# A change to a kernel

A Trainium2 kernel in raw Bass. Each change is traced through the code before it is run; then its result is given, and at the end why.

## The inputs

From the reference program:

~~~python
D_MODEL = 1024
BATCH = 1
SEQ = 4096
DEPTH = 1
CHUNK = 64
D_MIX = D_MODEL
SB_HEADS = 8
SB_HEAD_DIM = 64
SB_WIDTH = SB_HEADS * SB_HEAD_DIM
LRU_WIDTH = D_MIX - SB_WIDTH
LRU_BLOCKS = 8
LRU_BLOCK_W = LRU_WIDTH // LRU_BLOCKS
CONV_W = 4
RG_C = 8.0
Q_BLOCK = 128
N_GROUPS = 4
EXPERTS_PER_GROUP = 8
N_EXPERTS = N_GROUPS * EXPERTS_PER_GROUP
TOP_K_FINE = 2
D_EXPERT = 512
EPS = 1e-6
IN_COLS = 3 * SB_WIDTH + 2 * LRU_WIDTH
kernel_name = "hymba_stickbreak_rglru_hiermoe"
_drawn_inputs = setup_inputs
def setup_inputs(seed: int = 0) -> dict:
    key = jax.random.key(seed)
    ks = jax.random.split(key, 24)
    f32 = jnp.float32
    nrm = lambda k, shp, fan: jax.random.normal(k, shp, f32) * (fan ** -0.5)
    u_dec = jax.random.uniform(ks[10], (LRU_WIDTH,), f32, 0.9, 0.999)
    a0 = u_dec ** (1.0 / RG_C)
    lam = jnp.log(a0) - jnp.log1p(-a0)
    return {
        "x": jax.random.normal(ks[0], (BATCH, SEQ, D_MODEL), f32),
        "norm1_g": 1.0 + 0.05 * jax.random.normal(ks[1], (D_MODEL,), f32),
        "w_in": nrm(ks[2], (D_MODEL, IN_COLS), D_MODEL),
        "conv_w": nrm(ks[3], (CONV_W, LRU_WIDTH), CONV_W),
        "conv_b": 0.02 * jax.random.normal(ks[4], (LRU_WIDTH,), f32),
        "w_rgate": nrm(ks[5], (LRU_BLOCKS, LRU_BLOCK_W, LRU_BLOCK_W), LRU_BLOCK_W),
        "b_rgate": 0.02 * jax.random.normal(ks[6], (LRU_WIDTH,), f32),
        "w_igate": nrm(ks[7], (LRU_BLOCKS, LRU_BLOCK_W, LRU_BLOCK_W), LRU_BLOCK_W),
        "b_igate": 0.02 * jax.random.normal(ks[8], (LRU_WIDTH,), f32),
        "lam": lam,
        "sb_norm_g": 1.0 + 0.05 * jax.random.normal(ks[9], (SB_WIDTH,), f32),
        "lru_norm_g": 1.0 + 0.05 * jax.random.normal(ks[11], (LRU_WIDTH,), f32),
        "w_out": nrm(ks[12], (D_MIX, D_MODEL), D_MIX),
        "norm2_g": 1.0 + 0.05 * jax.random.normal(ks[13], (D_MODEL,), f32),
        "w_group": nrm(ks[14], (D_MODEL, N_GROUPS), D_MODEL),
        "b_group": 0.01 * jax.random.normal(ks[15], (N_GROUPS,), f32),
        "w_fine": nrm(ks[16], (D_MODEL, N_EXPERTS), D_MODEL),
        "b_fine": 0.01 * jax.random.normal(ks[17], (N_EXPERTS,), f32),
        "w_e_gate": nrm(ks[18], (N_EXPERTS, D_MODEL, D_EXPERT), D_MODEL),
        "w_e_up": nrm(ks[19], (N_EXPERTS, D_MODEL, D_EXPERT), D_MODEL),
        "w_e_down": nrm(ks[20], (N_EXPERTS, D_EXPERT, D_MODEL), D_EXPERT),
        "final_g": 1.0 + 0.05 * jax.random.normal(ks[21], (D_MODEL,), f32),
    }
def setup_inputs(seed=0):
    import zlib
    import numpy as np
    out = dict(_drawn_inputs(seed))
    spreads = {}
    factors = {'b_rgate': 6.326, 'b_igate': 5.089, 'b_group': 58.7, 'b_fine': 5.428}
    for name, (base, spread) in spreads.items():
        noise = np.random.default_rng([zlib.crc32(name.encode()), seed]).standard_normal(out[name].shape)
        drawn = base * np.exp(spread * noise) if base else spread * noise
        out[name] = __import__('jax').numpy.asarray(drawn.astype(out[name].dtype))
    for name, factor in factors.items():
        out[name] = (out[name] * factor).astype(out[name].dtype)
    return out
~~~

## The kernel

This version passes the check below. Parts that the changes do not touch are left out, as marked.

~~~python
from contextlib import ExitStack
import numpy as np
import concourse.bass as bass
from concourse import mybir
F32 = mybir.dt.float32
F32R = mybir.dt.float32r
BF16 = mybir.dt.bfloat16
I32 = mybir.dt.int32
U32 = mybir.dt.uint32
ALU = mybir.AluOpType
ACT = mybir.ActivationFunctionType
AX = mybir.AxisListType
P = 128
D = 1024
S = 4096
DC = D // P
GT = 512
NG = S // GT
TT = GT // P
NT = S // P
HD = 64
W_SB = 512
W_LRU = 512
# ... lines 24 to 29 left out
NGRP = 4
EPG = 8
NE = NGRP * EPG
DE = 512
FC = DE // P
TOPK = 2
MAX_TILES = S * TOPK // P + NE
WIDE = MAX_TILES + 2
MATRICES = 3
WM = D * DE // P
# ... lines 40 to 42 left out
VALID, LATER = S, 2 * S
ROW = 512
def alloc(nc, ctx):
    held = []
    def sem(name):
        held.append(nc.alloc_semaphore(name))
        return held[-1]
# ... lines 50 to 54 left out
    sb = lambda name, shape, dt=F32, align=32: ctx.enter_context(nc.sbuf_tensor(name, shape, dt, align_bytes=align))
    ps = lambda name, shape, dt=F32: ctx.enter_context(nc.psum_tensor(name, shape, dt))
    return sb, ps, sem
def hold(engine, k, semaphore, value):
    engine.wait_ge(semaphore, value)
    engine.sem_inc(k.passed, 1)
# ... lines 61 to 64 left out
        self.nc, self.k, self.io = nc, k, io
        self.filled, self.selected, self.loaded = sem("c_filled"), sem("c_selected"), sem("c_loaded")
# ... lines 67 to 84 left out
        k, io = self.k, self.io
# ... lines 86 to 91 left out
        for dst, src in ((k.b_router[:, 0:NGRP], io.b_group), (k.b_router[:, NGRP:], io.b_fine)):
            sp.dma_start(dst, src.unsqueeze(0).partition_broadcast(P)).then_inc(self.loaded, 16)
class NormedGroups:
    def __init__(self, nc, k, io, sb, ps, sem, tag):
        self.nc, self.k, self.io = nc, k, io
# ... lines 97 to 103 left out
        self.tr = [ps(f"{tag}tr{i}", [P, 2, TT, HD]) for i in range(2)]
# ... lines 105 to 112 left out
    def load(self, sp, G):
        for t in range(TT):
            sp.dma_start(self.x[:, t, :], self.io.x[bass.ds(G * GT + t * P, P), :]).then_inc(self.x_loaded[t], 16)
# ... lines 116 to 147 left out
    def high(self, act, G, steps=range(DC)):
# ... lines 149 to 151 left out
    def low(self, dve, G, steps=range(DC)):
# ... lines 153 to 176 left out
class RawWeights:
    def __init__(self, nc, src, cols, raw, sem, tag, depth=2):
        self.nc, self.src, self.raw, self.depth = nc, src, raw, depth
        self.arrived = [sem(f"{tag}w_arrived{i}") for i in range(depth)]
    def load(self, sp, c):
        i = c % self.depth
        sp.dma_start(self.raw[:, i, :], self.src[c * P:(c + 1) * P, :]).then_inc(self.arrived[i], 16)
class SplitWeights:
    def __init__(self, nc, src, cols, sb, sem, tag, gain=None, ahead=None):
# ... lines 186 to 189 left out
        self.raw, self.arrived, self.depth = self.source.raw, self.source.arrived, self.source.depth
        self.high_ready = sem(tag + "w_high_ready")
        self.low_ready = sem(tag + "w_low_ready")
    def load(self, sp, chunks=range(DC)):
        for c in chunks:
            if c >= self.depth:
                sp.wait_ge(self.low_ready, c - self.depth + 1)
            self.source.load(sp, c)
# ... lines 198 to 219 left out
class StoredGroups:
    def __init__(self, nc, io, hi, lo, early, banks, sem):
        self.nc, self.io, self.hi, self.lo, self.early, self.banks = nc, io, hi, lo, early, banks
# ... lines 223 to 225 left out
    def load(self, sp, G, first, last, dst_hi, dst_lo, loaded):
        for dst, src in ((dst_hi, self.io.u_hi), (dst_lo, self.io.u_lo)):
            rows = src[first * P:last * P, G * GT:(G + 1) * GT].rearrange("(c p) s -> p c s", p=P)
            sp.dma_start(f32(dst), rows).then_inc(loaded, 16)
# ... lines 230 to 250 left out
    def product(self, pe, odd, bank, weights, col, chunks, first=0, last=DC - 1):
# ... lines 252 to 265 left out
def qkv(nc, k, io, ug, const, next_weights, groups):
    with ExitStack() as outer:
        sb, ps, sem = alloc(nc, outer)
        weights = SplitWeights(nc, io.w_in[:, 0:3 * W_SB], 3 * W_SB, sb, sem, "qkv_", gain=k.g_norm1)
        with ExitStack() as ctx:
            sb, ps, sem = alloc(nc, ctx)
# ... lines 272 to 472 left out
def lru(nc, k, io, ahead, groups):
    with ExitStack() as outer:
        sb, ps, sem = alloc(nc, outer)
        weights = SplitWeights(nc, io.w_in[:, 3 * W_SB:], 2 * W_LRU, sb, sem, "lru_", gain=k.g_norm1, ahead=ahead)
# ... lines 477 to 480 left out
        with ExitStack() as ctx:
            sb, ps, sem = alloc(nc, ctx)
# ... lines 483 to 703 left out
            def dve_slope(dve):
                count = [0]
                def link(instruction):
                    count[0] += 1
                    instruction.then_inc(step, 1)
                    dve.wait_ge(step, count[0])
# ... lines 710 to 766 left out
def attention(nc, k, io, next_weights):
    units = [(G, c) for G in range(NG - 1, -1, -1) for c in range(G, -1, -1)]
    U = len(units)
    K = 4 * U
    SCORE_LEAD, TURN_LEAD = 8, 2
    scale = HD ** -0.5
    with ExitStack() as ctx:
        sb, ps, sem = alloc(nc, ctx)
# ... lines 775 to 778 left out
        later = sb("att_later", [P, GT])
# ... lines 780 to 917 left out
        def sigmoids(act, hp, step):
# ... lines 919 to 923 left out
            done = nc.scalar.activation(stay[:, step % 4, :, 0:width], z_pair[:, :, 0:width], ACT.Sigmoid, scale=-scale)
            done.then_inc(stay_ready, 1)
        def turned(act, hp, step):
# ... lines 927 to 964 left out
        def pairs_ahead(step):
            done = 8 * sum(c < G for G, c in units[:step % K // 4])
# ... lines 967 to 974 left out
        def results(dve, hp, step):
# ... lines 976 to 983 left out
            nc.vector.tensor_tensor(tiles(stage[:, bank_of(G), :]), tiles(out[bank_of(G)][:]), last_values,
                                    ALU.add).then_inc(out_copied, 1)
# ... lines 986 to 994 left out
        def _(dve):
            dve.sem_inc(stay_ready, 2)
            dve.sem_inc(scanned, 8)
            dve.sem_inc(av_done, 4)
            dve.sem_inc(out_copied, 2)
            for h in range(2):
                dve.sem_inc(rt_done[h], 12)
            dve.sem_inc(rt_copied, 1)
            nc.vector.memset(stay[:, :, :, GT:GT + 2], 1.0).then_inc(ones_set, 1)
# ... lines 1004 to 1045 stand in the diff
    with ExitStack() as outer:
        sb, ps, sem = alloc(nc, outer)
        weights = SplitWeights(nc, io.w_out, D, sb, sem, "mix_", gain=k.g_mix, ahead=raw_weights)
        with ExitStack() as ctx:
            sb, ps, sem = alloc(nc, ctx)
            RING = 4
            NR = NGRP + NE
# ... lines 1053 to 1055 left out
            raw = k.mix_raw
            hi = sb("mix_hi", [P, RING, DC, P], F32R, ROW)
            lo = sb("mix_lo", [P, RING, DC, P], F32R, ROW)
# ... lines 1059 to 1061 left out
            x = sb("mix_x", [P, RING, D])
            h = sb("mix_h", [P, RING, D])
# ... lines 1064 to 1074 stand in the diff
            sum2, rms2, rinv2 = sb("mix_sum2", [P, 1]), sb("mix_rms2", [P, 1]), sb("mix_rinv2", [P, 1])
            half_out = [[ps(f"mix_out{half}{n}", [P, GT]) for n in range(2)] for half in range(2)]
# ... lines 1077 to 1083 stand in the diff
            x_loaded = [sem(f"mix_x_loaded{i}") for i in range(RING)]
            hi_ready = sem("mix_hi_ready")
# ... lines 1086 to 1093 left out
            second_done = sem("mix_second_done")
# ... lines 1095 to 1103 left out
            logits_ready = sem("mix_logits_ready")
            stored = [sem(f"mix_stored{i}") for i in range(RING)]
# ... lines 1106 to 1113 left out
            def load(sp, G, t):
                load_mix(sp, k, io, G, t)
                load_x(sp, G, t)
# ... lines 1117 to 1126 left out
            def _(sp):
                for s in stored:
                    sp.sem_inc(s, 32)
# ... lines 1130 to 1133 left out
                sp.dma_start(g_norm2[:], io.norm2_g.unsqueeze(0).partition_broadcast(P)).then_inc(params, 16)
                with nc.allow_non_contiguous_dma(reason="router weights, once"):
                    sp.dma_start(w_router[:, :, 0:NGRP], io.w_group.rearrange("(c p) n -> p c n", p=P)).then_inc(params, 16)
                    sp.dma_start(w_router[:, :, NGRP:], io.w_fine.rearrange("(c p) n -> p c n", p=P)).then_inc(params, 16)
# ... lines 1138 to 1140 left out
                sp.dma_start(io.table.rearrange("(p a n) one -> p a (n one)", p=P, n=P),
                             k.g_dist[:].unsqueeze(1).to_broadcast([P, NE * S // (P * P), P])).then_inc(k.table_cleared, 16)
                sp_group(sp, 0, True, False)
                with sp.Fori(1, NG - 2) as G:
# ... lines 1145 to 1165 stand in the diff
                link(V.scalar_tensor_tensor(s_cand[:], s_pen[:], -2.0 * NE, along(NGRP), ALU.mult, ALU.add))
                link(V.tensor_reduce(s_first[:], s_cand[:], AX.X, ALU.min))
# ... lines 1168 to 1177 stand in the diff
                    link(V.tensor_reduce(first, s_eq[:], AX.X, ALU.min))
                    link(V.tensor_tensor(found, s_eq[:], spread(first, NE), ALU.is_equal))
# ... lines 1180 to 1187 stand in the diff
                    pool.wait_ge(sq_ready, T + 1)
                    pool.wait_ge(sums_done, T + 1)
                    pairs = sq[:, t % 2, :, :].rearrange("p (c two) s -> p c two s", two=2)
                    nc.gpsimd.tensor_tensor(sq2[:, t % 2, :, :], pairs[:, :, 0, :], pairs[:, :, 1, :], ALU.add).then_inc(sq2_ready, 1)
# ... lines 1192 to 1203 stand in the diff
                nc.gpsimd.memset(k.g_dist[:], 0.0).then_inc(cleared, 1)
                for block, rows in ((slice(0, TT), NG - 1), (slice(TT, NT - TT), 1), (slice(NT - TT, NT), 0)):
                    nc.gpsimd.iota(token_i[:, block], pattern=[[P, block.stop - block.start]], base=rows * GT,
                                   channel_multiplier=1).then_inc(tokens_made, 1)
                nc.gpsimd.memset(k.run[:], 0.0).then_inc(tokens_made, 1)
# ... lines 1209 to 1216 left out
            def pe_logits(pe, T, t):
                pe.wait_ge(u2_t_ready, T + 2)
                pe.wait_ge(logits_ready, T + 1)
# ... lines 1220 to 1229 left out
            def pe_first_tile(pe):
                pe.wait_ge(lo_ready, 1)
                for half in range(2):
                    for n in range(2):
                        pe.wait_ge((half_ready, h_ready)[half], n + 1)
                    for c in range(half * NP, half * NP + NP):
                        pe.wait_ge(weights.low_ready, c + 1)
                        for n in range(2):
# ... lines 1238 to 1241 left out
                            if c == half * NP + NP - 1:
                                end.then_inc((first_done, second_done)[half], 1)
                    if half == 0:
                        pe_sums(pe, 0, 0)
            def pe_group(pe, G, first, last):
                for t in range(RING):
# ... lines 1248 to 1253 left out
                    for half in range(2):
                        for n in range(2):
                            pe.wait_ge((half_ready, h_ready)[half], T * 2 + n + 1)
                            for c in range(half * NP, half * NP + NP):
                                for m, (a, w) in enumerate(((hi, weights.hi), (lo, weights.hi), (hi, weights.lo))):
# ... lines 1259 to 1266 stand in the diff
                                                           stop=(c == half * NP + NP - 1 and m == 2))
                            end.then_inc((first_done, second_done)[half], 1)
                        if half == 0:
                            pe_transposes(pe, T - 1, (t - 1) % RING)
# ... lines 1271 to 1284 stand in the diff
                act_hi(act, G, t)
                act_squares(act, G, t)
            def act_hi(act, G, t):
                T = G * RING + t
                act.wait_ge(raw_loaded[t], G * 16 + 16)
                act.wait_ge(second_done, T * 2 + 2)
                nc.scalar.activation(hi[:, t, :, :], raw[t], ACT.Copy).then_inc(hi_ready, 1)
            def act_squares(act, G, t):
                T = G * RING + t
                act.wait_ge(sq2_ready, T + 1)
                nc.scalar.activation(sq[:, t % 2, :, :], raw[t], ACT.Square).then_inc(sq_ready, 1)
# ... lines 1296 to 1337 left out
            def dve_group(dve, G, first, last):
                for t in range(RING):
# ... lines 1340 to 1346 left out
                    for n in range(2):
                        cols = slice(n * GT, (n + 1) * GT)
                        dve.wait_ge(first_done, T * 2 + n + 1)
                        nc.vector.scalar_tensor_tensor(h[:, t, cols], half_out[0][n][:], rinv[:, 0:1], x[:, t, cols],
                                                       ALU.mult, ALU.add).then_inc(half_ready, 1)
# ... lines 1352 to 1355 left out
                    for n in range(2):
                        cols = slice(n * GT, (n + 1) * GT)
                        dve.wait_ge(second_done, T * 2 + n + 1 + 2 * RING)
                        dve.wait_ge(half_ready, T * 2 + n + 3)
                        nc.vector.scalar_tensor_tensor(h[:, t, cols], half_out[1][n][:], rinv[:, 1:2], h[:, t, cols],
# ... lines 1361 to 1368 stand in the diff
                    dve.wait_ge(rinv2_ready, T + 2)
                    if first and t == 0:
# ... lines 1371 to 1379 stand in the diff
                                                    ALU.add).then_inc(tokens_made, 1)
                        dve.wait_ge(tokens_made, 4 + TOPK)
                        dve.wait_ge(k.table_cleared, 16)
                        dve.sem_inc(k.scattered, 1)
            @block.vector
            def _(dve):
                for s, start in ((sums_done, 2), (sq2_ready, 2), (rms_ready, 1), (rinv_ready, 1), (second_done, 2 * RING),
                                 (half_ready, 2), (h_ready, 2), (squared, 1), (rms2_ready, 1), (rinv2_ready, 1),
                                 (u2_ready, 1), (u2_t_ready, 1), (logits_done, 2), (logits_ready, 1)):
                    dve.sem_inc(s, start)
                dve.wait_ge(iota_made, 1)
                nc.vector.tensor_copy(k.iota[:], iota_i[:]).then_inc(select_step, 1)
                dve_low(dve, 0, 0)
# ... lines 1393 to 1400 stand in the diff
        self.src = [io.w_e_gate, io.w_e_up, io.w_e_down]
        self.chunks = [DC, DC, FC]
# ... lines 1403 to 1413 stand in the diff
                sp.wait_ge(self.low_ready[m], e * PIECES)
            one = self.src[m][bass.ds(e, 1)].rearrange("e (c p) n -> p (e c) n", p=P)
            sp.dma_start(self.raw[:, m, :].rearrange("p (c n) -> p c n", c=self.chunks[m]), one).then_inc(self.loaded[m], 16)
    def high(self, act, m, e):
        act.wait_ge(self.loaded[m], e * 16 + 16)
        for i in range(PIECES):
            cols = slice(i * WM // PIECES, (i + 1) * WM // PIECES)
            self.nc.scalar.activation(self.hi[:, m, cols], self.raw[:, m, cols], ACT.Copy).then_inc(self.high_ready[m], 1)
    def low(self, engine, m, e, pieces=range(PIECES)):
        for i in pieces:
            cols = slice(i * WM // PIECES, (i + 1) * WM // PIECES)
            engine.wait_ge(self.high_ready[m], e * PIECES + i + 1)
            engine.tensor_tensor(self.lo[:, m, cols], self.raw[:, m, cols], f32(self.hi[:, m, cols]),
                                 ALU.subtract).then_inc(self.low_ready[m], 1)
# ... lines 1428 to 1432 left out
def route(nc, k, io):
    with ExitStack() as ctx:
        sb, ps, sem = alloc(nc, ctx)
# ... lines 1436 to 1438 left out
        weight, later = sb("rt_weight", [P, TOPK, NT]), sb("rt_later", [P, 2, NT])
        part = sb("rt_part", [P, TOPK, NT])
        count_f, tiles_f, end_f, ones_e = (sb("rt_" + n, [P, NE]) for n in ("count_f", "tiles_f", "end_f", "ones_e"))
        count_i, tiles_i = sb("rt_count_i", [P, NE], I32), sb("rt_tiles_i", [P, NE], I32)
# ... lines 1443 to 1451 stand in the diff
        prefix_done, counted = sem("rt_prefix_done"), sem("rt_counted")
        facts_ready, tables_done, row_ready = sem("rt_facts_ready"), sem("rt_tables_done"), sem("rt_row_ready")
        codes_loaded, codes_turned = sem("rt_codes_loaded"), sem("rt_codes_turned")
        iota_ready, step, g_exp_ready, ratio_ready = sem("rt_iota_ready"), sem("rt_step"), sem("rt_g_exp_ready"), sem("rt_ratio_ready")
        by_code_ready = sem("rt_by_code_ready")
        weights = k.weights
        block = ctx.enter_context(nc.Block())
        @block.gpsimd
        def _(pool):
# ... lines 1461 to 1467 stand in the diff
            pool.indirect_dma_start(out=codes[:], out_offset=None, in_=io.table.rearrange("(r n) one -> r (n one)", n=P),
# ... lines 1469 to 1475 stand in the diff
                sp.dma_start(to[:, :, rows:rows + block.stop - block.start], k.by_code[:, :, block]).then_inc(k.weights_stored, 16)
        @block.scalar
        def _(act):
            nc.scalar.activation(g_exp[:].rearrange("p t n -> p (t n)"), k.g_dist[:], ACT.Exp).then_inc(g_exp_ready, 1)
            nc.scalar.activation(ratio[:], k.dist[:], ACT.Exp).then_inc(ratio_ready, 1)
# ... lines 1481 to 1490 stand in the diff
                last = nc.tensor.matmul(tables[0:1, i * P:(i + 1) * P], tile_facts[:, i:i + 1], k.ident[:], start=True, stop=True)
            last.then_inc(tables_done, 1)
            pe.wait_ge(codes_loaded, 16)
            nc.tensor.transpose(turned[:], codes[:], k.ident[:]).then_inc(codes_turned, 1)
        @block.vector
        def _(dve):
            count = [0]
            def link(instruction):
                count[0] += 1
                instruction.then_inc(step, 1)
                dve.wait_ge(step, count[0])
# ... lines 1502 to 1510 stand in the diff
            link(V.tensor_scalar(tiles_i[:], count_i[:], 7, None, ALU.logical_shift_right))
            link(V.tensor_copy(tiles_f[:], tiles_i[:]))
            link(V.tensor_scalar(tiles_f[:], tiles_f[:], 1.0, None, ALU.max))
            link(V.tensor_tensor_scan(end_f[:], ones_e[:], tiles_f[:], 0.0, ALU.mult, ALU.add))
# ... lines 1515 to 1539 left out
            for flag in range(2):
                link(V.tensor_tensor(part[:], weight[:], later[:, ::-1, :] if flag == 0 else later[:], ALU.mult))
                link(V.tensor_tensor(k.by_code[:, 2 * flag + 1, :], part[:, 0, :], part[:, 1, :], ALU.add))
            done(by_code_ready)
            dve.wait_ge(tables_done, 1)
# ... lines 1545 to 1563 stand in the diff
        xg = sb("ex_xg", [P, D])
# ... lines 1565 to 1575 left out
        gathered = k.x_gathered
# ... lines 1577 to 1591 left out
        def tiles(engine):
            return engine.value_load(k.tile_count[0:1, 0:1], min_val=NE, max_val=MAX_TILES)
        def expert(engine, T):
            return engine.value_load(k.tile_expert[0:1, bass.ds(T, 1)], min_val=0, max_val=NE - 1)
        def last_tile(engine, T):
            return engine.to_reg(engine.value_load(k.tile_last[0:1, bass.ds(T, 1)], min_val=0, max_val=1))
# ... lines 1598 to 1603 stand in the diff
        @block.gpsimd
        def _(pool):
            def x_index(T):
                nc.gpsimd.tensor_copy(index["x"][:], k.ids[:, 0, bass.ds(T, 1)]).then_inc(index_ready, 1)
            def gather_x():
                pool.indirect_dma_start(out=xg[:], out_offset=None, in_=io.u2,
                                        in_offset=bass.IndirectOffsetOnAxis(ap=index["x"][:], axis=0)).then_inc(gathered, 16)
            def h_index(T):
                nc.gpsimd.tensor_copy(index["h"][:], k.ids[:, 0, bass.ds(T, 1)]).then_inc(h_index_ready, 1)
            def gather_h():
                pool.indirect_dma_start(out=acc[:], out_offset=None, in_=io.h,
                                        in_offset=bass.IndirectOffsetOnAxis(ap=index["h"][:], axis=0)).then_inc(h_gathered, 16)
            def gather_weight(T):
                nc.gpsimd.tensor_copy(index["weight"][:], k.ids[:, 3, bass.ds(T, 1)]).then_inc(weight_index_ready, 1)
# ... lines 1618 to 1634 left out
                nc.gpsimd.tensor_copy(index["later"][:], k.ids[:, 2, bass.ds(T, 1)]).then_inc(out_free, 1)
            def scatter_first(T):
                for n in range(2):
                    hold(pool, k, y_ready[n], T + 2)
                nc.gpsimd.tensor_copy(index["first"][:], k.ids[:, 1, bass.ds(T, 1)]).then_inc(first_index_ready, 1)
# ... lines 1640 to 1659 left out
            gather_h()
# ... lines 1661 to 1666 stand in the diff
                middle(T)
            T = pool.value_load(k.tile_count[0:1, 1:2], min_val=NE - 2, max_val=MAX_TILES - 2)
# ... lines 1669 to 1828 left out
        def add_results(dve, T):
# ... lines 1830 to 1832 left out
            for n in range(2):
                cols = slice(n * GT, (n + 1) * GT)
                dve.wait_ge(down_done[n], T + 1)
                nc.vector.scalar_tensor_tensor(y[:, cols], down[n][:], slot_weight[:], acc[:, cols],
                                               ALU.mult, ALU.add).then_inc(y_ready[n], 1)
        def normalize_results(dve, T):
            dve.wait_ge(rms_ready, T + 1)
            dve.wait_ge(out_ready, T)
            nc.vector.reciprocal(rinv[:], rms[:]).then_inc(rinv_ready, 1)
# ... lines 1842 to 1847 stand in the diff
                dve.sem_inc(down_done[n], 1)
                dve.sem_inc(y_ready[n], 1)
# ... lines 1850 to 1855 stand in the diff
            x_low(dve, 0)
            for m in range(1, MATRICES):
# ... lines 1858 to 1890 left out
def routed_experts(nc, k, io):
    with ExitStack() as ctx:
# ... lines 1893 to 1898 stand in the diff
    pass
def build(nc, io):
    scratch = lambda name, shape, dt=F32: nc.dram_tensor("s_" + name, shape, dt, kind="Internal").ap()
    io.q_hi, io.q_lo = scratch("q_hi", [W_SB, S]), scratch("q_lo", [W_SB, S])
    io.k_hi, io.k_lo = scratch("k_hi", [W_SB, S]), scratch("k_lo", [W_SB, S])
    io.dv = scratch("dv", [S, W_SB])
    io.u_hi, io.u_lo = scratch("u_hi", [D, S]), scratch("u_lo", [D, S])
    io.mix_t = scratch("mix_t", [D, S])
    io.h = scratch("h", [S, D])
    io.u2 = scratch("u2", [S, D])
    io.table = scratch("table", [NE * S, 1])
    io.weight_table = scratch("weight_table", [P * P, 1])
    with ExitStack() as ctx:
        sb, ps, sem = alloc(nc, ctx)
# ... lines 1913 to 1915 left out
        k.table_cleared, k.table_scattered = sem("table_cleared"), sem("table_scattered")
        k.scattered = sem("scattered")
        k.rank_step, k.ranked = sem("rank_step"), sem("ranked")
# ... lines 1919 to 1923 left out
        k.rest, k.ones_bf, k.ones = sb("rest", [P, P], BF16), sb("ones_bf", [P, P], BF16), sb("ones", [P, 1])
# ... lines 1925 to 1935 left out
        with ExitStack() as first:
# ... lines 1937 to 1939 left out
            raw = nc.alloc_sbuf_tensor_at("lru_w_raw", [P, 2, 2 * W_LRU], F32, offset=arena)
            with ExitStack() as front:
# ... lines 1942 to 1944 left out
                lru_raw = RawWeights(nc, io.w_in[:, 3 * W_SB:], 2 * W_LRU, raw, sem_front, "lru_")
                early = nc.alloc_sbuf_tensor_at("lru_early", [P, 5, 2, GT], F32R, offset=arena + 4 * GT * 4)
                groups = StoredGroups(nc, io, ug.hi, ug.lo, early, ug.tr, sem_front)
# ... lines 1948 to 1950 left out
        k.logits = sb("logits", [P, TT * (NGRP + NE)])
# ... lines 1952 to 1967 stand in the diff
          "sb_norm_g", "lru_norm_g", "w_out", "norm2_g", "w_group", "b_group", "w_fine", "b_fine",
          "w_e_gate", "w_e_up", "w_e_down", "final_g"]
# ... lines 1970 to 1973 left out
    io, arrays = Names(), {}
# ... lines 1975 to 1981 left out
        io.__dict__[name] = ap
    io.out = nc.dram_tensor("out", (batch * S, D), F32, kind="ExternalOutput").ap()
# ... lines 1984 to 1986 left out
~~~

## The check

Each version is built for the chip and then run in the instruction-level simulator with its race detector on. The run must end, and the outputs must be finite and agree with the reference within bounds. A version can fail by a data race, a semaphore race, a deadlock, NaN or inf, wrong values, a read of memory that it has not written, or a refusal by the build. The simulator fills memory that was never written with NaN and refuses most reads of bytes that still belong to an earlier tile.

## Change 1, to the kernel above

~~~diff
--- before.py
+++ after.py
@@ -1004,42 +1004,46 @@
             dve.wait_ge(later_ready, 2)
             dve.wait_ge(ones_set, 1)
             over_heads(dve, dve_pair)
+PT = 2
+NH = NT // PT
 RANK_STEPS = 9
-def group_prefix(pe, nc, k, prefix):
+def pair_prefix(pe, nc, k, prefix):
     both = k.both[:].rearrange("p (t e) -> p t e", e=NE)
     out = prefix.rearrange("p (t e) -> p t e", e=NE)
     nc.tensor.matmul(out, k.rest[:], both, start=True, stop=False)
-    nc.tensor.matmul(out, k.ones_bf[:], k.run[:].unsqueeze(1).to_broadcast([P, TT, NE]), start=False, stop=False)
-    for t in range(TT):
-        last = nc.tensor.matmul(out[:, t:, :], k.ones_bf[:], both[:, t:t + 1, :].to_broadcast([P, TT - t, NE]),
-                                start=False, stop=(t == TT - 1))
+    nc.tensor.matmul(out, k.ones_bf[:], k.run[:].unsqueeze(1).to_broadcast([P, PT, NE]), start=False, stop=False)
+    for t in range(PT):
+        last = nc.tensor.matmul(out[:, t:, :], k.ones_bf[:], both[:, t:t + 1, :].to_broadcast([P, PT - t, NE]),
+                                start=False, stop=(t == PT - 1))
     return last
-def group_ranks(dve, nc, k, prefix, G, prefix_done, done):
+def pair_ranks(dve, nc, k, prefix, h, prefix_done, last=False):
     count = [0]
     V = nc.vector
     def link(instruction):
         count[0] += 1
         instruction.then_inc(k.rank_step, 1)
-        dve.wait_ge(k.rank_step, G * RANK_STEPS + count[0])
-    tokens = bass.ds(G * TT, TT)
+        dve.wait_ge(k.rank_step, h * RANK_STEPS + count[0])
+    tokens = bass.ds(h * PT, PT)
     first = k.first[:, :, tokens]
     link(V.tensor_tensor(k.later[:], first[:, 0, :], first[:, 1, :], ALU.is_gt))
-    dve.wait_ge(k.scattered, G + 1)
+    dve.wait_ge(k.scattered, h + 1)
     for c, sign in enumerate((LATER, -LATER)):
         link(V.scalar_tensor_tensor(k.code[:, c, :], k.later[:], float(sign), k.token_code[:, c, tokens], ALU.mult, ALU.add))
-    dve.wait_ge(prefix_done, done)
+    dve.wait_ge(prefix_done, 1 if last else h + 1)
     flat = lambda ap: ap.rearrange("p c t e -> p c (t e)")
-    link(V.tensor_tensor(flat(k.picked[:]), flat(k.hot[:]), prefix.unsqueeze(1).to_broadcast([P, TOPK, TT * NE]), ALU.mult))
+    link(V.tensor_tensor(flat(k.picked[:]), flat(k.hot[:]), prefix.unsqueeze(1).to_broadcast([P, TOPK, PT * NE]), ALU.mult))
     link(V.tensor_reduce(k.rank[:], k.picked[:], AX.X, ALU.add))
     link(V.scalar_tensor_tensor(k.rank[:], first, float(S), k.rank[:], ALU.mult, ALU.add))
     link(V.tensor_scalar(k.place[:], k.rank[:], float(2 * NE * S), None, ALU.add))
     dve.sem_inc(k.ranked, 1)
+    if last:
+        return
     with nc.allow_low_precision(reason="whole numbers up to 128"):
         link(V.tensor_reduce(k.added[:], k.both[:].rearrange("p (t e) -> p e t", e=NE), AX.X, ALU.add))
     link(V.tensor_tensor(k.run[:], k.run[:], k.added[:], ALU.add))
 def scatter_codes(pool, k, io):
     for c in range(TOPK):
-        for t in range(TT):
+        for t in range(PT):
             pool.indirect_dma_start(out=io.table, out_offset=bass.IndirectOffsetOnAxis(ap=k.place[:, c, t:t + 1], axis=0),
                                     in_=k.code[:, c, t:t + 1], in_offset=None).then_inc(k.table_scattered, 16)
 def mix(nc, k, io, raw_weights):
@@ -1064,11 +1068,11 @@
             u2 = nc.alloc_sbuf_tensor_at("mix_u2", [P, RING, D], F32, offset=MIX_TOP - 8 * D * 4)
             u2_t = sb("mix_u2_t", [P, 2, DC, P])
             iota_i = sb("mix_iota_i", [P, P], I32)
-            s_fine, s_eq = (sb("mix_s_" + n, [P, TT, NE]) for n in ("fine", "eq"))
+            s_fine, s_eq = (sb("mix_s_" + n, [P, PT, NE]) for n in ("fine", "eq"))
             token_i = sb("mix_token_i", [P, NT], I32)
-            s_cand, s_pen = (sb("mix_s_" + n, [P, TT, NGRP]) for n in ("cand", "pen"))
-            s_max, s_first = (sb("mix_s_" + n, [P, TT]) for n in ("max", "first"))
-            s_top = [sb(f"mix_s_top{i}", [P, TT]) for i in range(TOPK)]
+            s_cand, s_pen = (sb("mix_s_" + n, [P, PT, NGRP]) for n in ("cand", "pen"))
+            s_max, s_first = (sb("mix_s_" + n, [P, PT]) for n in ("max", "first"))
+            s_top = [sb(f"mix_s_top{i}", [P, PT]) for i in range(TOPK)]
             SELECT_STEPS = 21
             iota_made, select_step = sem("mix_iota_made"), sem("mix_select_step")
             rms, rinv = sb("mix_rms", [P, 2]), sb("mix_rinv", [P, 2])
@@ -1077,7 +1081,7 @@
             sums = ps("mix_sums", [P, 2])
             tr = [ps(f"mix_tr{i}", [P, GT]) for i in range(2)]
             logits = ps("mix_logits", [P, NR])
-            prefix = tr[0][:, 0:TT * NE]
+            prefix = tr[0][:, 0:PT * NE]
             tokens_made, cleared, prefix_done = sem("mix_tokens_made"), sem("mix_cleared"), sem("mix_prefix_done")
             params = sem("mix_params")
             raw_loaded = k.mix_raw_loaded
@@ -1145,21 +1149,25 @@
                     sp_group(sp, G, False, False)
                 sp_group(sp, NG - 2, False, False)
                 sp_group(sp, NG - 1, False, True)
+                sp.wait_ge(second_done, 2 * RING + 2 * NT)
+                for m, src in enumerate((io.w_e_gate, io.w_e_up)):
+                    sp.dma_start(k.ew_early[:, m, :].rearrange("p (c n) -> p c n", c=DC),
+                                 src[0:1].rearrange("e (c p) n -> p (e c) n", p=P)).then_inc(k.ew_loaded[m], 16)
                 for s in stored:
                     sp.wait_ge(s, 32 * (NG + 1))
-            def select(dve, G):
+            def select(dve, h, part):
                 count = [0]
                 V = nc.vector
                 def link(instruction):
                     count[0] += 1
                     instruction.then_inc(select_step, 1)
-                    dve.wait_ge(select_step, G * SELECT_STEPS + count[0] + 1)
-                spread = lambda ap, n: ap.unsqueeze(2).to_broadcast([P, TT, n])
-                along = lambda n: k.iota[:, 0:n].unsqueeze(1).to_broadcast([P, TT, n])
+                    dve.wait_ge(select_step, h * SELECT_STEPS + count[0] + 1)
+                spread = lambda ap, n: ap.unsqueeze(2).to_broadcast([P, PT, n])
+                along = lambda n: k.iota[:, 0:n].unsqueeze(1).to_broadcast([P, PT, n])
                 grouped = lambda ap: ap.rearrange("p t (g e) -> p t g e", g=NGRP)
-                logit = k.logits[:].rearrange("p (t n) -> p t n", n=NR)
-                g_dist = k.g_dist[:, bass.ds(G * TT * NGRP, TT * NGRP)].rearrange("p (t n) -> p t n", n=NGRP)
-                dve.wait_ge(logits_ready, G * TT + TT + 1)
+                logit = k.logits[:].rearrange("p (t n) -> p t n", n=NR)[:, part * PT:(part + 1) * PT, :]
+                g_dist = k.g_dist[:, bass.ds(h * PT * NGRP, PT * NGRP)].rearrange("p (t n) -> p t n", n=NGRP)
+                dve.wait_ge(logits_ready, h * PT + PT + 1)
                 link(V.tensor_reduce(s_max[:], logit[:, :, 0:NGRP], AX.X, ALU.max))
                 link(V.tensor_tensor(g_dist, logit[:, :, 0:NGRP], spread(s_max[:], NGRP), ALU.subtract))
                 link(V.tensor_scalar(s_pen[:], g_dist, 0.0, None, ALU.is_equal))
@@ -1168,10 +1176,10 @@
                 link(V.tensor_tensor(s_pen[:], s_cand[:], spread(s_first[:], NGRP), ALU.is_equal))
                 link(V.tensor_scalar(s_pen[:], s_pen[:], -MASKED, MASKED, ALU.mult, ALU.add))
                 link(V.tensor_tensor(grouped(s_fine[:]), grouped(logit[:, :, NGRP:]),
-                                     s_pen[:].unsqueeze(3).to_broadcast([P, TT, NGRP, EPG]), ALU.add))
+                                     s_pen[:].unsqueeze(3).to_broadcast([P, PT, NGRP, EPG]), ALU.add))
                 for c in range(TOPK):
                     found = k.hot[:, c, :, :]
-                    first = k.first[:, c, bass.ds(G * TT, TT)]
+                    first = k.first[:, c, bass.ds(h * PT, PT)]
                     link(V.tensor_reduce(s_top[c][:], s_fine[:], AX.X, ALU.max))
                     link(V.tensor_tensor(s_eq[:], s_fine[:], spread(s_top[c][:], NE), ALU.is_equal))
                     link(V.scalar_tensor_tensor(s_eq[:], s_eq[:], -2.0 * NE, along(NE), ALU.mult, ALU.add))
@@ -1180,8 +1188,11 @@
                     if c == 0:
                         link(V.scalar_tensor_tensor(s_fine[:], found, 3 * MASKED, s_fine[:], ALU.mult, ALU.add))
                 link(V.tensor_tensor(k.both[:].rearrange("p (t e) -> p t e", e=NE), k.hot[:, 0, :, :], k.hot[:, 1, :, :], ALU.add))
-                link(V.tensor_tensor(k.dist[:, bass.ds(G * TT, TT)], s_top[1][:], s_top[0][:], ALU.subtract))
+                link(V.tensor_tensor(k.dist[:, bass.ds(h * PT, PT)], s_top[1][:], s_top[0][:], ALU.subtract))
                 assert count[0] == SELECT_STEPS
+            def scatters_landed(pool, pairs):
+                hold(pool, k, k.table_scattered, pairs * (16 * TOPK * PT))
+                pool.sem_inc(k.scattered, 1)
             def pool_group(pool, G, first, last):
                 for t in range(RING):
                     T = G * RING + t
@@ -1192,12 +1203,15 @@
                     pool.wait_ge(sq2_ready, T + 3)
                     halves = sq2[:, t % 2, :, :].rearrange("p (h two) s -> p h two s", two=2)
                     nc.gpsimd.tensor_tensor(sq4[:, t % 2, :, :], halves[:, :, 0, :], halves[:, :, 1, :], ALU.add).then_inc(sq4_ready, 1)
-                    if t == 2 and not first:
-                        hold(pool, k, k.ranked, G)
+                    if t % 2 == 0 and not first:
+                        hold(pool, k, k.ranked, G * 2 + t // 2 - 1)
                         scatter_codes(pool, k, io)
-                    if t == 3 and not first:
-                        hold(pool, k, k.table_scattered, G * (16 * TOPK * TT))
-                        pool.sem_inc(k.scattered, 1)
+                    if t % 2 == 1 and not first:
+                        scatters_landed(pool, G * 2 + t // 2 - 1)
+                if last:
+                    pool.wait_ge(k.ranked, NH - 1)
+                    scatter_codes(pool, k, io)
+                    scatters_landed(pool, NH - 1)
             @block.gpsimd
             def _(pool):
                 nc.gpsimd.iota(iota_i[:], pattern=[[1, P]], base=0, channel_multiplier=0).then_inc(iota_made, 1)
@@ -1259,8 +1273,8 @@
                                     if (half, n, c, m) == (0, 1, NP - 1, 2):
                                         pe.wait_ge(u2_ready, T + 1)
                                         pe.wait_ge(u2_t_ready, T)
-                                        if t == 2 and not first:
-                                            pe.wait_ge(k.rank_step, G * RANK_STEPS)
+                                        if t % 2 == 0 and not first:
+                                            pe.wait_ge(k.rank_step, (G * 2 + t // 2 - 2) * RANK_STEPS + 4)
                                     end = nc.tensor.matmul(half_out[half][n][:], a[:, t, c, :],
                                                            w[:, c, n * GT:(n + 1) * GT],
                                                            start=(c == half * NP and m == 0),
@@ -1271,14 +1285,15 @@
                     if first and t == 1:
                         pe.wait_ge(params, 48)
                     pe_logits(pe, T - 1, (t - 1) % RING)
-                    if t == 1 and not first:
-                        pe.wait_ge(select_step, G * SELECT_STEPS + 1)
-                        group_prefix(pe, nc, k, prefix).then_inc(prefix_done, 1)
+                    if t == 3 or t == 1 and not first:
+                        pe.wait_ge(select_step, (G * 2 + t // 2) * SELECT_STEPS + 1)
+                        pair_prefix(pe, nc, k, prefix).then_inc(prefix_done, 1)
             @block.tensor
             def _(pe):
                 groups(pe, pe_group)
                 hold(pe, k, u2_ready, NT + 1)
                 hold(pe, k, u2_t_ready, NT)
+                hold(pe, k, k.rank_step, (NH - 2) * RANK_STEPS + 4)
                 pe_transposes(pe, NT - 1, RING - 1)
                 pe_logits(pe, NT - 1, RING - 1)
             def act_inputs(act, G, t):
@@ -1361,8 +1376,8 @@
                                                        ALU.mult, ALU.add).then_inc(h_ready, 1)
                     if not (first and t == 0):
                         dve_logits(dve, T - 1, (t - 1) % RING)
-                    if t == 1 and not first:
-                        group_ranks(dve, nc, k, prefix, G - 1, prefix_done, G)
+                    if t == 3 or t == 1 and not first:
+                        pair_ranks(dve, nc, k, prefix, G * 2 + t // 2 - 1, prefix_done)
                     dve.wait_ge(rms2_ready, T + 2)
                     dve.wait_ge(u2_ready, T + 1)
                     nc.vector.reciprocal(rinv2[:], rms2[:]).then_inc(rinv2_ready, 1)
@@ -1371,9 +1386,9 @@
                         dve.wait_ge(params, 48)
                     nc.vector.scalar_tensor_tensor(u2[:, t, :], h[:, t, :], rinv2[:], g_norm2[:],
                                                    ALU.mult, ALU.mult).then_inc(u2_ready, 1)
-                    if t == 0 and not first:
-                        select(dve, G - 1)
-                    if t == 3 and first:
+                    if t == 2 or t == 0 and not first:
+                        select(dve, G * 2 + t // 2 - 1, 1 - t // 2)
+                    if t == 1 and first:
                         dve.wait_ge(tokens_made, 4)
                         for c in range(TOPK):
                             nc.vector.tensor_scalar(k.token_code[:, c, :], token_i[:], float(VALID + c * LATER), None,
@@ -1393,8 +1408,8 @@
                 weights.low(dve)
                 groups(dve, dve_group)
                 dve_logits(dve, NT - 1, RING - 1)
-                dve.wait_ge(select_step, (NG - 1) * SELECT_STEPS + 1)
-                select(dve, NG - 1)
+                dve.wait_ge(select_step, (NH - 1) * SELECT_STEPS + 1)
+                select(dve, NH - 1, 1)
 class ExpertWeights:
     def __init__(self, nc, k, io, sb, sem):
         self.nc, self.k = nc, k
@@ -1403,11 +1418,11 @@
         self.raw = sb("ew_raw", [P, MATRICES, WM])
         self.hi = sb("ew_hi", [P, MATRICES, WM], F32R, ROW)
         self.lo = sb("ew_lo", [P, MATRICES, WM], F32R, ROW)
-        self.loaded = [sem(f"ew_loaded{m}") for m in range(MATRICES)]
+        self.loaded = k.ew_loaded
         self.high_ready = [sem(f"ew_high_ready{m}") for m in range(MATRICES)]
         self.low_ready = [sem(f"ew_low_ready{m}") for m in range(MATRICES)]
-    def load(self, sp, e):
-        for m in range(MATRICES):
+    def load(self, sp, e, matrices=range(MATRICES)):
+        for m in matrices:
             if not isinstance(e, int):
                 hold(sp, self.k, self.low_ready[m], e * PIECES)
             elif e > 0:
@@ -1443,9 +1458,8 @@
         lane_i, lane = sb("rt_lane_i", [P, 1], I32), sb("rt_lane", [P, 1])
         met, tile_facts, begun = sb("rt_met", [P, 3, NE]), sb("rt_tile_facts", [P, 2]), sb("rt_begun", [P, 1])
         row_f, row_i = sb("rt_row_f", [P, 1]), sb("rt_row_i", [P, 1], I32)
-        codes, code_i = sb("rt_codes", [P, P]), sb("rt_code_i", [P, WIDE], I32)
-        word = sb("rt_word", [P, 2, WIDE], I32)
-        prefix = ps("rt_prefix", [P, TT * NE])
+        codes = sb("rt_codes", [P, P])
+        prefix = ps("rt_prefix", [P, PT * NE])
         total = ps("rt_total", [P, NE])
         turned = ps("rt_turned", [P, P])
         tables = ps("rt_tables", [1, 2 * P])
@@ -1461,7 +1475,7 @@
             nc.gpsimd.iota(lane_i[:], pattern=[[0, 1]], base=0, channel_multiplier=1).then_inc(iota_ready, 1)
             nc.gpsimd.memset(ones_e[:], 1.0).then_inc(iota_ready, 1)
             nc.gpsimd.memset(k.by_code[:], 0.0).then_inc(iota_ready, 1)
-            pool.wait_ge(k.ranked, NG)
+            pool.wait_ge(k.ranked, NH)
             scatter_codes(pool, k, io)
             pool.wait_ge(row_ready, 1)
             pool.wait_ge(k.table_scattered, 16 * TOPK * NT)
@@ -1469,7 +1483,6 @@
                                     in_offset=bass.IndirectOffsetOnAxis(ap=row_i[:], axis=0)).then_inc(codes_loaded, 16)
         @block.sync
         def _(sp):
-            weights.load(sp, 0)
             sp.wait_ge(by_code_ready, 1)
             to = io.weight_table.rearrange("(p f t) one -> p f (t one)", p=P, t=NT)
             for block, rows in ((slice(0, TT), NT - TT), (slice(TT, NT - TT), TT), (slice(NT - TT, NT), 0)):
@@ -1481,10 +1494,10 @@
             weights.high(act, 0, 0)
         @block.tensor
         def _(pe):
-            group_prefix(pe, nc, k, prefix[:]).then_inc(prefix_done, 1)
+            pair_prefix(pe, nc, k, prefix[:]).then_inc(prefix_done, 1)
             nc.tensor.matmul(total[:], k.ones_bf[:], k.run[:], start=True, stop=False)
-            for t in range(TT):
-                last = nc.tensor.matmul(total[:], k.ones_bf[:], k.both[:, t * NE:(t + 1) * NE], start=False, stop=(t == TT - 1))
+            for t in range(PT):
+                last = nc.tensor.matmul(total[:], k.ones_bf[:], k.both[:, t * NE:(t + 1) * NE], start=False, stop=(t == PT - 1))
             last.then_inc(counted, 1)
             pe.wait_ge(facts_ready, 1)
             for i in range(2):
@@ -1502,9 +1515,9 @@
             def done(sem_ready):
                 dve.sem_inc(sem_ready, 1)
             V = nc.vector
+            pair_ranks(dve, nc, k, prefix[:], NH - 1, prefix_done, True)
+            dve.wait_ge(iota_ready, 3)
             dve.wait_ge(counted, 1)
-            group_ranks(dve, nc, k, prefix[:], NG - 1, prefix_done, 1)
-            dve.wait_ge(iota_ready, 3)
             link(V.tensor_copy(lane[:], lane_i[:]))
             link(V.tensor_scalar(count_f[:], total[:], float(P - 1), None, ALU.add))
             link(V.tensor_copy(count_i[:], count_f[:]))
@@ -1545,19 +1558,15 @@
             for i, table in enumerate((k.tile_expert, k.tile_last)):
                 link(V.tensor_copy(table[:], tables[0:1, i * P:i * P + WIDE]))
             dve.wait_ge(codes_turned, 1)
-            link(V.tensor_copy(code_i[:], turned[:, 0:WIDE]))
-            link(V.tensor_scalar(k.ids[:, 0, :], code_i[:], VALID - 1, None, ALU.bitwise_and))
-            link(V.tensor_scalar(k.ids[:, 1, :], code_i[:], VALID, None, ALU.bitwise_xor))
-            link(V.tensor_scalar(k.ids[:, 2, :], code_i[:], VALID + LATER, None, ALU.bitwise_xor))
-            link(V.tensor_scalar(word[:, 0, :], code_i[:], P - 1, None, ALU.bitwise_and))
-            link(V.tensor_scalar(word[:, 1, :], code_i[:], 7, None, ALU.logical_shift_right))
-            link(V.scalar_tensor_tensor(k.ids[:, 3, :], word[:, 0, :], float(P), word[:, 1, :], ALU.mult, ALU.add))
+            link(V.tensor_copy(k.code_i[:], turned[:, 0:WIDE]))
+            link(V.tensor_scalar(k.ids[:, 0, :], k.code_i[:], VALID - 1, None, ALU.bitwise_and))
 def experts(nc, k, io):
     with ExitStack() as ctx:
         sb, ps, sem = alloc(nc, ctx)
         weights = k.weights
         index = {use: sb(f"ex_index_{use}", [P, 1], I32) for use in ("x", "h", "first", "later", "weight")}
         slot_weight, weight_index_ready = sb("ex_slot_weight", [P, 1]), sem("ex_weight_index_ready")
+        ids_ready = sem("ex_ids_ready")
         acc, out, junk = sb("ex_acc", [P, D]), sb("ex_out", [P, D]), sb("ex_junk", [P, D])
         g_final = sb("ex_g_final", [P, D])
         total, rms, rinv = sb("ex_total", [P, 1]), sb("ex_rms", [P, 1]), sb("ex_rinv", [P, 1])
@@ -1598,6 +1607,8 @@
         @block.sync
         def _(sp):
             sp.dma_start(g_final[:], io.final_g.unsqueeze(0).partition_broadcast(P)).then_inc(params, 16)
+            sp.wait_ge(gathered, 16)
+            weights.load(sp, 0, (2,))
             weights.load(sp, 1)
             with sp.Fori(2, NE) as e:
                 weights.load(sp, e)
@@ -1661,6 +1672,7 @@
             next_x(1)
             next_x(2)
             pool.wait_ge(k.weights_stored, 48)
+            pool.wait_ge(ids_ready, 5)
             gather_weight(0)
             middle(0)
             with pool.Fori(1, pool.value_load(k.tile_count[0:1, 1:2], min_val=NE - 2, max_val=MAX_TILES - 2)) as T:
@@ -1842,6 +1854,15 @@
             dve.wait_ge(rinv_ready, T + 1)
             dve.wait_ge(out_free, T)
             nc.vector.scalar_tensor_tensor(out[:], y[:], rinv[:], g_final[:], ALU.mult, ALU.mult).then_inc(out_ready, 1)
+        def spread_codes(dve):
+            code, word = k.code_i, k.word
+            nc.vector.tensor_scalar(k.ids[:, 1, :], code[:], VALID, None, ALU.bitwise_xor).then_inc(ids_ready, 1)
+            nc.vector.tensor_scalar(k.ids[:, 2, :], code[:], VALID + LATER, None, ALU.bitwise_xor).then_inc(ids_ready, 1)
+            nc.vector.tensor_scalar(word[:, 0, :], code[:], P - 1, None, ALU.bitwise_and).then_inc(ids_ready, 1)
+            nc.vector.tensor_scalar(word[:, 1, :], code[:], 7, None, ALU.logical_shift_right).then_inc(ids_ready, 1)
+            dve.wait_ge(ids_ready, 4)
+            nc.vector.scalar_tensor_tensor(k.ids[:, 3, :], word[:, 0, :], float(P), word[:, 1, :], ALU.mult,
+                                           ALU.add).then_inc(ids_ready, 1)
         @block.vector
         def _(dve):
             for n in range(2):
@@ -1850,6 +1871,7 @@
             for s in (squared, rms_ready, rinv_ready, out_ready):
                 dve.sem_inc(s, 2)
             dve.sem_inc(out_free, 1)
+            spread_codes(dve)
             dve.wait_ge(params, 16)
             dve.wait_ge(h_index_ready, 1)
             weights.low(dve, 0, 0)
@@ -1893,6 +1915,7 @@
         sb, ps, sem = alloc(nc, ctx)
         k.weights = ExpertWeights(nc, k, io, sb, sem)
         k.by_code = sb("by_code", [P, 4, NT])
+        k.code_i, k.word = sb("code_i", [P, WIDE], I32), sb("code_word", [P, 2, WIDE], I32)
         route(nc, k, io)
         experts(nc, k, io)
 class Names:
@@ -1952,16 +1975,18 @@
         k.iota = sb("iota", [P, P])
         k.g_dist, k.dist = sb("g_dist", [P, NT * NGRP]), sb("dist", [P, NT])
         k.first = sb("first", [P, TOPK, NT])
-        k.hot = sb("hot", [P, TOPK, TT, NE])
-        k.picked = sb("picked", [P, TOPK, TT, NE])
-        k.both = sb("both", [P, TT * NE], BF16)
+        k.hot = sb("hot", [P, TOPK, PT, NE])
+        k.picked = sb("picked", [P, TOPK, PT, NE])
+        k.both = sb("both", [P, PT * NE], BF16)
         k.added, k.run = sb("added", [P, NE], BF16), sb("run", [P, NE], BF16)
         k.token_code = sb("token_code", [P, TOPK, NT])
-        k.later, k.rank = sb("later", [P, TT]), sb("rank", [P, TOPK, TT])
-        k.code, k.place = sb("code", [P, TOPK, TT]), sb("place", [P, TOPK, TT], I32)
+        k.later, k.rank = sb("later", [P, PT]), sb("rank", [P, TOPK, PT])
+        k.code, k.place = sb("code", [P, TOPK, PT]), sb("place", [P, TOPK, PT], I32)
         k.tile_expert, k.tile_last = sb("tile_expert", [1, WIDE], I32), sb("tile_last", [1, WIDE], I32)
         k.ids = sb("ids", [P, 4, WIDE], I32)
         k.tile_count = sb("tile_count", [1, 2], I32)
+        k.ew_loaded = [sem(f"ew_loaded{m}") for m in range(MATRICES)]
+        k.ew_early = nc.alloc_sbuf_tensor_at("ew_early", [P, 2, WM], F32, offset=-(-nc.sbuf_base // 32) * 32)
         mix(nc, k, io, out_weights)
         routed_experts(nc, k, io)
 INPUTS = ["x", "norm1_g", "w_in", "conv_w", "conv_b", "w_rgate", "b_rgate", "w_igate", "b_igate", "lam",
~~~

### Trace

1. Hunks in order.
- Rank helpers: group of TT=4 becomes pair of PT=2, NH=16; `rank_step`, `scattered`, `prefix_done`, `ranked` count per pair; `last` skips the `k.run` update.
- `s_*` tiles and `prefix` (in `tr[0]`) shrink to PT.
- mix sync: waits `second_done`, loads expert 0 gate and up into `k.ew_early`, increments `k.ew_loaded[0..1]`.
- `select(dve, h, part)`: half of `k.logits`, waits per pair.
- `pool_group`: scatter at even t, `scatters_landed` at odd t, tail when `last`.
- PE: `rank_step` wait at even t, `pair_prefix` at t=1,3, new hold at the end.
- DVE: `pair_ranks` at t=1,3, `select` at t=0,2, token codes at t=1.
- `ExpertWeights`: `loaded` is `k.ew_loaded`; `load` takes `matrices`.
- route: waits NH, drops `weights.load(sp, 0)`, ranks pair 15 first, `k.code_i`; `ids[1..3]` move to `spread_codes` in experts (`ids_ready`).
- experts sync: matrix 2 of expert 0 after `gathered`.
- build: smaller tiles, `ew_loaded`, `ew_early` at `nc.sbuf_base`.

2. Pair schedule on DVE. `select`: G=0,t=2 gives h=0, part 0; G=1,t=0 gives h=1, part 1; G=1,t=2 gives h=2; G=7,t=2 gives h=14; the tail gives h=15. `pair_ranks`: (0,3) h=0, (1,1) h=1, (7,3) h=14, route h=15. `logits_ready` starts at 1; h=0 waits 3, two tiles, and `dve_logits(T-1)` at t=1,2 has produced tiles 0,1. h=1 waits 5; tile 3 comes at (1,0) before the select. Are logits overwritten early? Tile 4 goes to slot 0 at (1,1), after select h=0 and its links. Closed by the links.

3. `pair_prefix`. At (0,3): `(G*2 + t//2)*21 + 1` = 22, select h=0 complete (`select_step` holds 1 from the iota copy). (1,1): 43, h=1. (7,3): 316, h=14. `prefix_done` reaches h+1 at pair h, which `pair_ranks` waits for. Does the prefix read `k.run` before its update? Select h follows ranks h-1 on DVE, whose last link waits on the `k.run` add; the PE wait on select h covers it. Does select h+1 overwrite `k.both` under the PE read? Ranks h waits `prefix_done` h+1 earlier on DVE.

4. Bank of `tr[0]`. The DVE read of `prefix` is link 4 of ranks h. PE waits `(G*2 + t//2 - 2)*9 + 4`: (1,0) gives 4, h=0, ranked at (0,3); (1,2) gives 13, h=1; (7,2) gives 121, h=13; the end hold 14*9+4 = 130 covers h=14 before the final `pe_transposes`. At G=0 no prefix precedes t=3. Each transpose after a prefix is thus behind the read. A cycle? DVE at odd t reaches `pair_ranks` after `h_ready` and logits of T-1, both issued on PE before the prefix; PE's wait comes one tile later. No cycle. Whether ACT has left `tr[0]` before the prefix rests on `pe.wait_ge(u2_t_ready, T + 2)` in `pe_logits`, just before it.

5. Pool and `scattered`. DVE gives 1 at (0,1). Ranks h waits h+1. Pool scatters at (1,0) after `ranked` ≥ 1 (pair 0), (1,2) after 2, (7,2) after 14 (pair 13), tail after 15 (pair 14), route after 16. `scatters_landed` at (1,1): pairs = 2+0-1 = 1, 64 increments = 4 DMAs × 16, `scattered` becomes 2, which ranks h=1 needs. (7,3): pairs = 14, value 896, `scattered` 15 for h=14. Tail: 960, `scattered` 16 for h=15. Totals: 16×64 = 1024 = `16 * TOPK * NT`. `k.place` and `k.code` are rewritten only after that wait. Does Pool at (1,1) depend on DVE's stalled ranks? Its waits are `sq_ready`, `sums_done`, `sq2_ready`, for tile 5's first half, which precede ranks at (1,1); the producers of `sums_done` are left out. Each hold covers every scatter issued so far, so the wait value is unambiguous.

6. Token codes at (0,1) wait `tokens_made` 4 (three iotas, the `k.run` memset), then 6, then `table_cleared`; first use is (0,3). Select h=0 writes `k.g_dist` at (0,2), while the table clear reads `k.g_dist`: `dve.wait_ge(k.table_cleared, 16)` at (0,1) comes before it.

7. `rank_step` in route: h=15 waits 135+1..7; 15 full pairs give 135. `prefix_done` there is the route semaphore, value 1. `total` reads `k.run` and `k.both`; with `last` nothing writes `k.run`, so moving `counted` later is harmless, and `total` = run (pairs 0..14) + pair 15.

8. The new name `ew_early`. Writer: the mix sync DMAs into `k.ew_early[:, 0:2]`, 2×4096×4 = 32768 bytes per partition. Reader: `weights.high(act, 0, 0)` waits `self.loaded[0]` ≥ 16 and reads `self.raw[:, 0, cols]`, which is `ew_raw`, a separate tensor from `sb`. Who writes `ew_raw[:, 0:2]` for expert 0? `weights.load(sp, 0)` is gone, and `load(sp, 0, (2,))` covers only matrix 2. Under the name `ew_raw`, no instruction writes those bytes before the first read. The design leans on addresses: `ew_early` sits at `sbuf_base` rounded to 32; mix frees its tensors on exit; `self.raw` is the first printed `sb` in `routed_experts`, alignment 32. It would start at the same offset, and 3×16384 bytes cover the 32768. Physically the values would be right.

9. Does that overlap also collide inside mix? Mix's first allocation is `SplitWeights` for `w_out`, at the same base; its layout (lines 186–189) is left out. The DMA waits `second_done` ≥ 8 + 64 = 72, the last output matmul, after which `weights.hi` and `weights.lo` are no longer read. If 32768 bytes stay within those, the write is ordered. `hi` alone for 8 chunks × 1024 columns × 4 bytes is 32768.

10. The read under the check's rule. The simulator refuses most reads of bytes that still belong to an earlier tile. The bytes ACT reads as `ew_raw` were last written as `ew_early`, and `ew_raw` is allocated after that write. The earlier `alloc_sbuf_tensor_at` tensors printed (`lru_w_raw`, `lru_early`, `mix_u2`) are written and read under one name, so they give no support for a hand-over between names. Either the read is refused as stale, or, if the offsets differ, it meets bytes not written as `ew_raw`. Both fall on the first `activation` of `high(act, 0, 0)` in route, on every schedule.

11. Remaining places. `loaded` counts: m=0,1 reach 16 in mix, m=2 in experts; e=1 waits 32, issued behind `low_ready`. `gathered` ≥ 16 on sync is the first x gather; later gathers on `xg` follow consumption. `spread_codes`: four independent writes, wait 4, then `ids[3]`; Pool waits 5 before `gather_weight(0)`. Reads of `ids[1]` and `ids[2]` appear later, in `scatter_first` and `free_out`, whose call sites are partly left out. The increments 1..4 come from one engine. `k.code_i` is written in route with a link.

12. Weighing. The pair counts close at steps 2–7. The one certain fault is step 10: expert 0's gate weights are read through `ew_raw` although only `ew_early` was written. A possible race in step 9 depends on unprinted layout and ranks lower. The forecast is a refused read of stale or unwritten bytes at the start of route.

Verdict before the run: it reads memory that it has not written, or goes out of bounds (chance of passing: 30 in 100).

### Result

The version read memory that it had not written, or went out of bounds.

~~~text
RuntimeError: Attempt to read data for sbuf tensor ew_raw (id: 129) accessed memory that's potentially conflicting with
  - ew_early_19332 (line 1989, 
~~~

## Why change 1 failed

Another version passed the same check. Against the failing version:

~~~diff
--- before.py
+++ after.py
@@ -1151,7 +1151,7 @@
                 sp_group(sp, NG - 1, False, True)
                 sp.wait_ge(second_done, 2 * RING + 2 * NT)
                 for m, src in enumerate((io.w_e_gate, io.w_e_up)):
-                    sp.dma_start(k.ew_early[:, m, :].rearrange("p (c n) -> p c n", c=DC),
+                    sp.dma_start(k.ew_raw[:, m, :].rearrange("p (c n) -> p c n", c=DC),
                                  src[0:1].rearrange("e (c p) n -> p (e c) n", p=P)).then_inc(k.ew_loaded[m], 16)
                 for s in stored:
                     sp.wait_ge(s, 32 * (NG + 1))
@@ -1415,7 +1415,8 @@
         self.nc, self.k = nc, k
         self.src = [io.w_e_gate, io.w_e_up, io.w_e_down]
         self.chunks = [DC, DC, FC]
-        self.raw = sb("ew_raw", [P, MATRICES, WM])
+        self.raw = k.ew_raw
+        sb("ew_raw_room", [P, MATRICES, WM])
         self.hi = sb("ew_hi", [P, MATRICES, WM], F32R, ROW)
         self.lo = sb("ew_lo", [P, MATRICES, WM], F32R, ROW)
         self.loaded = k.ew_loaded
@@ -1986,7 +1987,7 @@
         k.ids = sb("ids", [P, 4, WIDE], I32)
         k.tile_count = sb("tile_count", [1, 2], I32)
         k.ew_loaded = [sem(f"ew_loaded{m}") for m in range(MATRICES)]
-        k.ew_early = nc.alloc_sbuf_tensor_at("ew_early", [P, 2, WM], F32, offset=-(-nc.sbuf_base // 32) * 32)
+        k.ew_raw = nc.alloc_sbuf_tensor_at("ew_raw", [P, MATRICES, WM], F32, offset=-(-nc.sbuf_base // 32) * 32)
         mix(nc, k, io, out_weights)
         routed_experts(nc, k, io)
 INPUTS = ["x", "norm1_g", "w_in", "conv_w", "conv_b", "w_rgate", "b_rgate", "w_igate", "b_igate", "lam",
~~~

The message reports a read of `ew_raw` that conflicts with `ew_early`. In mix, the sync queue writes expert 0's gate and up weights into `k.ew_early[:, m, :]`, 2 × 4096 × 4 = 32768 bytes per partition at the rounded `nc.sbuf_base`. `ExpertWeights` later allocates `sb("ew_raw", [P, MATRICES, WM])`, and the named conflict shows that the two overlap. With `weights.load(sp, 0)` removed from route, nothing writes `ew_raw[:, 0:2]` for expert 0. The reader is likely `weights.high(act, 0, 0)`, which passes `self.loaded[0]` at 16 and reads `self.raw[:, 0, cols]`; the message does not print the instruction.

The rule comes from the check and the message: the simulator refuses most reads through one tensor of bytes last written under another. In the kernel before the change, `weights.load(sp, 0)` wrote `ew_raw` itself and so protected that same read.

The repair places one tensor `k.ew_raw`, points the DMA at it, sets `self.raw = k.ew_raw`, and allocates `ew_raw_room` (3 × 16384 = 49152 bytes), likely to keep `ew_hi` and `ew_lo` off those bytes. Writer and reader now go through one tensor, which removes the conflict in the message; `ew_raw_room` still depends on where the allocator places it.

A chip would likely read correct weights if both tensors start at the same offset, since `ew_loaded` orders the read; the message shows overlap, not equal starts, and this was not run.

The trace in hindsight. Steps 8 and 10 decided it: the DMA writes `ew_early`, the reader uses `ew_raw`. The message settles step 10's alternative as a conflict with `ew_early`, not unwritten memory.

Step 6's counts hold. Step 8's "It would start at the same offset" and "Physically the values would be right" were guesses about the allocator; only overlap is shown. Step 9 rested on the left-out `SplitWeights` layout; the passing version keeps the same offset, the same two matrices and the wait for 72, and no race was reported there in the simulator. Steps 5 and 11 leaned on left-out producers and call sites. The pair counts (22, 43, 316, 130, 896, 960, 1024, 135) recount correctly.

To carry over. When a load is moved earlier into a tensor placed with `alloc_sbuf_tensor_at`, check that the later reader uses that same tensor. Most reads of a second allocation that lands on the same bytes are refused by the simulator when they come before it has been written under its own name.
